# A change to a kernel

A Trainium2 kernel in raw Bass. Each change is traced through the code before it is run; then its result is given, and at the end why.

## The inputs

From the reference program:

~~~python
D_MODEL = 2048
BATCH = 1
SEQ = 256
DEPTH = 1
D_MIX = D_MODEL
SSD_WIDTH = D_MIX // 2
ATT_WIDTH = D_MIX - SSD_WIDTH
SSD_HEAD_DIM = 64
SSD_HEADS = SSD_WIDTH // SSD_HEAD_DIM
SSD_GROUPS = 2
SSD_STATE = 128
SSD_CHUNK = 128
CONV_WIDTH = 4
CONV_CH = SSD_WIDTH + 2 * SSD_GROUPS * SSD_STATE
ATT_HEAD_DIM = 64
ATT_HEADS = ATT_WIDTH // ATT_HEAD_DIM
ATT_KV_HEADS = 4
ATT_GROUP = ATT_HEADS // ATT_KV_HEADS
KV_WIDTH = ATT_KV_HEADS * ATT_HEAD_DIM
CMP_BLOCK = 32
CMP_STRIDE = 16
CMP_HIDDEN = 256
SEL_BLOCK = 64
N_SELECT = 16
WINDOW = 512
Q_BLOCK = 128
N_BRANCH = 3
ROPE_THETA = 500000.0
ROPE_DIM = ATT_HEAD_DIM // 4
D_FF = -((-8 * D_MODEL) // (3 * 256)) * 256
NORM_EPS = 1e-6
NEG_INF = -1e30
FORCE_SCORE = 1e4
IN_WIDTHS = (SSD_WIDTH, CONV_CH, SSD_HEADS, ATT_WIDTH, KV_WIDTH, KV_WIDTH, KV_WIDTH, KV_WIDTH, KV_WIDTH, KV_WIDTH, ATT_HEADS * N_BRANCH)
D_IN = sum(IN_WIDTHS)
A_HEAD_DIM = 128
A_WIDTH = D_MODEL // 2
A_HEADS = A_WIDTH // A_HEAD_DIM
A_CHUNK = 64
def setup_inputs(seed=0):
    out = dict(first_inputs(seed))
    for name, value in second_inputs(seed + 1).items():
        if name != "x":
            out[name + "_2"] = value
    return out
def setup_inputs(seed=0):
    import zlib
    import numpy as np
    out = dict(_drawn_inputs(seed))
    spreads = {}
    factors = {'conv_b': 3.892,
     'cmp_pe_k': 8.0,
     'b_fox_f_2': 6.386,
     'hgrn_norm_w_2': 6.011,
     'norm_mix_post_2': 3.464,
     'norm_ffn_pre_2': 3.327,
     'norm_ffn_post_2': 4.973}
    for name, (base, spread) in spreads.items():
        noise = np.random.default_rng([zlib.crc32(name.encode()), seed]).standard_normal(out[name].shape)
        drawn = base * np.exp(spread * noise) if base else spread * noise
        out[name] = jnp.asarray(drawn.astype(out[name].dtype))
    for name, factor in factors.items():
        out[name] = (out[name] * factor).astype(out[name].dtype)
    return out
~~~

## The kernel

This version passes the check below. Parts that the changes do not touch are left out, as marked.

~~~python
import numpy as np
import concourse.bass as bass
from concourse import mybir
from contextlib import ExitStack
P = 128
D = 2048
T = 256
KT = D // P
CH = 512
FF = 5632
NCH = FF // CH
GROUPS = [(0, 4), (4, 8), (8, 11)]
NRAW = 5
NSPL = 4
# ... lines 15 to 29 left out
class Engine:
    def __init__(self, sem):
        self.sem, self.n, self.queue, self.seen = sem, 0, [], {}
    def do(self, fn, inc=True):
        self.n += inc
        self.queue.append((fn, inc))
        return (self.sem, self.n)
    def wait(self, *marks):
        for m in marks:
            if m is not None and self.seen.get(m[0].name, 0) < m[1]:
                self.seen[m[0].name] = m[1]
                self.queue.append((m, None))
    def last(self):
        return (self.sem, self.n) if self.n else None
    def play(self, eng):
        for fn, inc in self.queue:
# ... lines 46 to 51 left out
def build(nc, ins, out, tap=None):
# ... lines 53 to 58 left out
    MUL, ADD, SUB, MAX, MIN = ALU.mult, ALU.add, ALU.subtract, ALU.max, ALU.min
    ctx = ExitStack()
    with ctx:
# ... lines 62 to 66 left out
        whi = sb("whi", [P, NSPL, 1024], R)
        wlo = sb("wlo", [P, NSPL, 1024], R)
# ... lines 69 to 71 left out
        scr = sb("scr", [P, 2, D])
# ... lines 73 to 76 left out
        WN = (nc.sbuf_bytes_remaining // 4 - 64) // 2 * 2
# ... lines 78 to 82 left out
        def C(name, rows=P):
            o, w = OFF[name]
            return cst[0:rows, o:o + w]
        V = Engine(sem("s_dve"))
        A = Engine(sem("s_act"))
        E = Engine(sem("s_pe"))
        S = Engine(sem("s_sp"))
# ... lines 90 to 93 left out
        s_out = sem("s_out")
# ... lines 95 to 117 left out
        def act(o, i, f=ACT.Copy, w=(), own=True, **kw):
            A.wait(*w)
            if own:
                A.wait(A.last())
            return A.do(lambda e: e.activation(o, i, f, **kw))
        def tt(o, a, b, op, w=(), own=True):
            V.wait(*w)
            if own:
                V.wait(V.last())
            return V.do(lambda e: e.tensor_tensor(o, a, b, op))
# ... lines 128 to 144 left out
        def tp(o, i, inc=False, w=()):
            E.wait(*w)
            k = i.shape[0]
            return E.do(lambda e: e.transpose(o, i, C("ident")[0:k, 0:k]), inc)
# ... lines 149 to 166 left out
        def item(name, src, kind, ks, ncols, opnd="x", rawonly=False):
            items.append(dict(name=name, src=src, kind=kind, ks=ks, nc=ncols, op=opnd, raw=rawonly))
        def kpairs(a, b):
            return [[k, k + 1] for k in range(a, b, 2)]
        w_in1, w_n1, cmp1, w_outd, gu1, dn1 = (ins[n] for n in ("w_in1", "w_n1", "cmp1", "w_out1", "gu1", "dn1"))
        names = ["k", "q0", "q1", "v", "c", "x0", "x1", "x2", "z0", "z1"]
        kinds = dict(k="feat", q="feat", v="tok", c="feat", x="feat", z="tok")
        for n, nm in enumerate(names):
            item("1" + nm, w_in1[n], kinds[nm[0]], kpairs(0, KT), CH)
            if nm == "v":
                item("1g", w_n1, "thin", [list(range(KT))], 64)
            if nm == "x0":
                item("1mk", cmp1[0], "cmp", [list(range(4 * u, 4 * u + 4)) for u in range(4)], 256, rawonly=True)
                item("1mv", cmp1[1], "cmp", [list(range(4 * u, 4 * u + 4)) for u in range(4)], 256, rawonly=True)
        for c in range(4):
            item(f"1oa{c}", w_outd[c][4:8], "tok", kpairs(0, 8), CH, "h")
        for c in range(4):
            item(f"1os{c}", w_outd[c][0:4], "tok", kpairs(8, 16), CH, "h")
        def ffn_items(b, gu, dn):
            for g, (c0, c1) in enumerate(GROUPS):
                for c in range(c0, c1):
                    item(f"{b}fg{c}", gu[0][c], "tok", kpairs(0, KT), CH)
                    item(f"{b}fu{c}", gu[1][c], "tok", kpairs(0, KT), CH)
                for c in range(4):
                    item(f"{b}fd{g}_{c}", dn[c][2 * c0:2 * c1], "tok", kpairs(0, 4 * (c1 - c0)), CH, "h")
        ffn_items(1, gu1, dn1)
        w_in2 = ins["w_in2"]
        names = (["af0", "af1", "aq0", "aq1", "ai0", "ai1", "ag0", "ag1", "bq0", "bq1", "bk0", "bk1", "bv0", "bv1"]
                 + [f"ga{c}" for c in range(4)] + [f"gb{c}" for c in range(4)])
        for n, nm in enumerate(names):
            item("2" + nm, w_in2[n], "feat" if nm[:2] in ("af", "aq", "bq", "bk") else "tok", kpairs(0, KT), CH)
            if nm == "bv1":
                item("2bf", ins["w_n2"], "thin", [list(range(KT))], 8)
        for c in range(4):
            item(f"2ua{c}", ins["w_up"][0][c], "tok", kpairs(0, 8), CH)
        for c in range(4):
            item(f"2ub{c}", ins["w_up"][1][c], "tok", kpairs(8, 16), CH)
        for c in range(4):
            item(f"2o{c}", ins["w_o"][c], "tok", kpairs(0, KT), CH, "h")
        ffn_items(2, ins["gu2"], ins["dn2"])
        units = []
        for it in items:
# ... lines 209 to 215 stand in the diff
                if j >= NRAW:
                    old = units[j - NRAW]
                    if "freed" not in old:
                        return
                    S.wait(*old["freed"])
                u = units[j]
                slot = j % NRAW
                S.queue.append((lambda e, u=u, slot=slot: e.dma_start(raw[:, slot, 0:u["n"]], u["src"]).then_inc(s_raw[slot], 16), False))
                u["landed"] = (s_raw[slot], 16 * (j // NRAW + 1))
                state["dma"] += 1
        split_free = [None] * NSPL
        def pump_split(upto):
            while state["split"] <= min(upto, len(units) - 1):
                j = state["split"]
                state["split"] += 1
                u = units[j]
# ... lines 232 to 239 stand in the diff
                lo = tt(wlo[:, s, 0:n], raw[:, r, 0:n], whi[:, s, 0:n].bitcast(F), SUB, w=(hi, split_free[s]), own=False)
                u["hi"], u["lo"] = hi, lo
                split_free[s] = None
                u["freed"] = (hi, lo)
                pump_dma()
        pair_free = [[], []]
        opnd_ready = {"x": [None] * KT, "h": [None] * KT}
        opnds = {"x": (xhi, xlo), "h": (hhi, hlo)}
        later = []
        def due(n):
            for t in [t for t in later if t[0] <= n]:
                later.remove(t)
                t[1]()
        pe_units = [0]
        pair_at = [0]
        held = []
        def run_item(it, evac, defer=False):
            pair = pair_at[0] % 2
            pair_at[0] += 1
            banks = [ps[:, 2 * pair, :], ps[:, 2 * pair + 1, :]]
            hi_t, lo_t = opnds[it["op"]]
            nU = len(it["ks"])
            ncol = it["nc"]
            for ui in range(nU):
                gi = it["first"] + ui
                u = units[gi]
                pump_split(gi + NSPL - 1)
                pump_dma()
                if ui == 0:
                    E.wait(*pair_free[pair])
                if it["raw"]:
                    E.wait(u["landed"])
                    w4 = raw[:, gi % NRAW, 0:u["n"]].rearrange("p (k n) -> p k n", n=ncol)
                    kv = 0 if it["name"] == "1mk" else 1
                    for kk, k in enumerate(u["ks"]):
                        last = mm(banks[0][0:60, 0:256], flat[:, kv, k, :], w4[:, kk, :], start=(k == 0), stop=(k == 15),
                                  inc=(kk == len(u["ks"]) - 1), w=flat_ready if kk == 0 else ())
# ... lines 277 to 332 left out
        def flush():
            for t in list(later):
                later.remove(t)
                t[1]()
# ... lines 337 to 347 left out
        ones = C("OS")[:, 0:128]
        class Row:
            def __init__(self, width, chunks):
                self.width, self.parts, self.rs, self.m = width, small(2, chunks), small(2), None
            def add(self, tb, c, src, w):
                self.m = act(junk[:, 0:src.shape[1]], src, ACT.Square, accum_out=self.parts[:, tb, c:c + 1], w=w)
            def finish(self):
                p, r = self.parts, self.rs
                m = self.m
                if p.shape[2] > 1:
                    m = vdo(lambda e: e.reduce_sum(r, p, AX), w=(m,))
                else:
                    m = vcopy(r, p[:, :, 0], w=(m,))
                m = ts(r, r, 1.0 / self.width, EPS, MUL, ADD, w=(m,))
                m = act(r, r, ACT.Sqrt, w=(m,))
                self.m = vdo(lambda e: e.reciprocal(r, r), w=(m,))
                return self.m
        def warm(src, w=()):
            act(junk[:, 1:2], src, ACT.Sqrt, w=w)
        RB2 = RB[:, :].unsqueeze(1).to_broadcast([P, 2, T])
        def spread(rs, w):
# ... lines 369 to 373 left out
            for tb in range(2):
                m = mm(pb[:, tb * 128:tb * 128 + 128], rsq[:, tb, :], C("ident"), inc=(tb == 1), w=(m,))
# ... lines 376 to 379 left out
        def evac_split(dst, k, pb, m, wcols, prior):
            hi_t, lo_t = opnds[dst]
            A.wait(*prior)
            V.wait(*prior)
            if wcols is None:
# ... lines 385 to 387 left out
            else:
                for j in range(2):
                    hi = act(hi_t[:, k + j, :], pb[:, j * 256:j * 256 + 256], w=(m,), scale=wcols(k + j), own=False)
                for j in range(2):
                    lo = stt(lo_t[:, k + j, :], pb[:, j * 256:j * 256 + 256], wcols(k + j), hi_t[:, k + j, :].bitcast(F), MUL, SUB, w=(hi,))
            opnd_ready[dst][k] = opnd_ready[dst][k + 1] = (hi, lo)
            return (hi, lo)
        def tiles_T(dst, k, col, marks, wcols=None, prior=(), src=scr):
            b = B.get()
            pb = B.ap(b)
            for j in range(2):
                for tb in range(2):
                    m = tp(pb[:, j * 256 + tb * 128:j * 256 + tb * 128 + 128], src[:, tb, col + j * 128:col + j * 128 + 128],
                           inc=(j == 1 and tb == 1), w=marks)
            ms = evac_split(dst, k, pb, m, wcols, prior)
            B.put(b, *ms)
            return m
        G = W_(8192, 2, CH)
        Hb = W_(8192 + 1024, 2, CH)
        bcw = W_(WN - 512 - 2048, D)
        bc_n = [0]
        def load_bcw(i, marks):
            def go():
                S.wait(*marks)
                S.queue.append((lambda e: e.dma_start(bcw, ins["wb"][i]).then_inc(s_bc, 16), False))
# ... lines 413 to 416 left out
        def ffn(b, acc_first, row, done, side=None, before=()):
            dst = h if b == 1 else scr
            def ev_gate(it, banks, last):
                ms = []
                for tb in range(2):
                    ms.append(act(G[:, tb, :], banks[tb], ACT.Silu, w=(last, fst.get("g_free"), row.m) + tuple(before), scale=row.rs[:, tb:tb + 1]))
                fst["g"] = ms[-1]
                return ms
            def ev_up(it, banks, last):
# ... lines 426 to 431 left out
                def transposes():
                    for j in range(0, 4, 2):
                        fst["h_free"] = tiles_T("h", 4 * (c - g0) + j, j * 128, (ms[-1],), prior=(fst.get("down"),), src=Hb)
                later.append((pe_units[0] + 2, transposes))
                return ms
            def ev_down(it, banks, last):
                c = int(it["name"].split("_")[1])
# ... lines 439 to 466 left out
        hid = W_(15232, 2, 2, 60)
# ... lines 468 to 474 left out
        hidT = W_(19536, 2, 256)
# ... lines 476 to 489 left out
        R1 = {}
# ... lines 491 to 528 left out
        def rope(src, dst, ntile, ready):
            pend = None
            for t in list(range(0, ntile, 2)) + [None]:
                if pend is not None:
                    b, m, p = pend
                    rv = RT[:, 0:512].rearrange("p (a b) -> p a b", a=2)
                    tt(dst[:, p:p + 2, :], src[:, p:p + 2, :], bc(C("cos"), 1, [P, 2, T]), MUL, w=ready)
                    m = tt(rv, B.ap(b).rearrange("p (a b) -> p a b", a=2), bc(C("sin"), 1, [P, 2, T]), MUL, w=(m,), own=False)
                    B.put(b, m)
                    R1["rope"] = tt(dst[:, p:p + 2, :], dst[:, p:p + 2, :], rv, ADD)
                if t is not None:
                    b = B.get()
                    m = mm(B.ap(b), C("perm"), src[:, t:t + 2, :].rearrange("p a b -> p (a b)"), inc=True, w=ready)
                    pend = (b, m, t)
                yield
        def attend(tasks):
# ... lines 545 to 550 left out
            for i in range(n + 5):
# ... lines 552 to 565 left out
                if 1 <= i < n + 1:
# ... lines 567 to 569 left out
                    mk = C("cm")[:, 256 - Kn:256]
                    V.wait(t["sm"], sx_free[j % 2])
                    for r in range(t["nh"]):
                        t["sx"] = V.do(lambda e, r=r, pb=pb, mn=mn, mk=mk, Kn=Kn, sc=t["scale"], sx=sx: e.tensor_tensor_reduce(
                            out=sx[:, r * Kn:r * Kn + Kn], in0=pb[:, r * Kn:r * Kn + Kn], in1=mk, scale=-sc, scalar=3e38,
# ... lines 575 to 603 left out
        def att_o(tb, hh):
            return scr[:, tb, 1024 + hh * 512:1024 + hh * 512 + 512].rearrange("p (h d) -> p h d", h=8)
        def attention1():
            E.wait(R1["rope"], R1["1v"])
            tasks = []
            def task(tb, hh, br, g, r0, nh, first, lastt):
# ... lines 610 to 612 left out
                    for r in range(nh):
                        m = mm(pb[:, r * Kn:r * Kn + Kn], qr[p0:p0 + 64, (g // 2) * 4 + r0 + r, tb * 128:tb * 128 + 128],
                               kr[p0:p0 + 64, br * 2 + g // 2, 0:Kn], inc=(r == nh - 1))
                    return m
                def values(po, pt):
                    for r in range(nh):
                        for kb in range(nb):
                            q = r * nb + kb
                            c = (4 * (g % 2) + r0 + r) * 64
                            m = mm(po[:, c:c + 64], pt[:, q * 128:q * 128 + 128], vt[:, kb, br * 256 + g * 64:br * 256 + g * 64 + 64],
                                   start=(kb == 0), stop=(kb == nb - 1), inc=(r == nh - 1 and kb == nb - 1))
                    return m
                t = dict(Kn=Kn, nh=nh, scale=0.125, scores=scores, values=values, new=first)
                if lastt:
                    n0 = len(tasks) + 1 - 8 // nh
                    def fin(po, pv, pm):
                        w8 = wgt[:, 0:8].rearrange("p (a b) -> p a b", b=nh)
                        z8 = zsum[:, n0:n0 + 8 // nh, 0:nh]
                        vdo(lambda e: e.reciprocal(w8, z8), w=(pm, R1["1g"]))
                        gv = gs[:, tb, :].rearrange("p (h b) -> p h b", b=3)[:, 8 * hh:8 * hh + 8, br + 1]
                        tt(wgt[:, 0:8], wgt[:, 0:8], gv, MUL)
                        o = att_o(tb, hh)
                        pv_ = po.rearrange("p (h d) -> p h d", h=8)
                        if br == 0:
                            tt(o, pv_, bc(wgt[:, 0:8], 2, [P, 8, 64]), MUL, w=(pv,))
                        else:
                            rt = RT[:, 0:512].rearrange("p (h d) -> p h d", h=8)
                            m = tt(rt, pv_, bc(wgt[:, 0:8], 2, [P, 8, 64]), MUL, w=(pv,))
                            tt(o, o, rt, ADD)
                    t["fin"] = fin
                tasks.append(t)
            for tb in range(2):
                nh = 4 if tb == 0 else 2
                for hh in range(2):
                    for br in range(2):
                        part = [(g, r0) for g in (2 * hh, 2 * hh + 1) for r0 in range(0, 4, nh)]
                        for x, (g, r0) in enumerate(part):
                            task(tb, hh, br, g, r0, nh, x == 0, x == len(part) - 1)
# ... lines 651 to 657 stand in the diff
            w2v = C("w2v").rearrange("p (a b) -> p a b", a=2)
            for ht in range(2):
                m = mm(pb[:, 0:60], w2k[:, ht, :], hid[:, 0, ht, :], start=(ht == 0), stop=(ht == 1), inc=(ht == 1), w=hs)
            a = act(kcT, pb[:, 0:60], w=(m,))
            B.put(b, a)
            for ht in range(2):
                vcopy(hrep[:, ht, :].rearrange("p (g r i) -> p g r i", g=4, r=4),
                      hid[:, 1, ht, :].rearrange("p (g i) -> p g i", g=4).unsqueeze(2).to_broadcast([P, 4, 4, 15]), w=hs)
            mh = V.last()
            for gp in range(2):
                b = B.get()
                pb = B.ap(b)
                for ht in range(2):
                    m = mm(pb[0:120, 0:64], hrep[:, ht, gp * 120:gp * 120 + 120], w2v[:, ht, :],
                           start=(ht == 0), stop=(ht == 1), inc=(ht == 1), w=(mh,))
                m = tt(BD[0:120, gp, :].rearrange("p (c d) -> p c d", c=8), bc(pb[0:120, 0:64], 1, [120, 8, 64]),
                       bc(C("bd", 120), 2, [120, 8, 64]), MUL, w=(m,))
                B.put(b, m)
            mbd = m
            mt = E.last()
            yield
            for tb in range(2):
                bs = [B.get(), B.get()]
                for par in range(2):
                    for g2 in range(2):
                        for r in range(4):
                            p0, g = par * 64, 2 * g2 + par
                            m = mm(B.ap(bs[par])[:, (4 * g2 + r) * 15:(4 * g2 + r) * 15 + 15], qf[p0:p0 + 64, g2 * 4 + r, tb * 128:tb * 128 + 128],
                                   kcT[p0:p0 + 64, g * 15:g * 15 + 15], inc=(g2 == 1 and r == 3), w=(a,))
                yield
                s = SX[:, 0:240].rearrange("p (h i) -> p h i", i=15)
                s4 = SX[:, 0:240].rearrange("p (a b c) -> p a b c", a=2, b=2)
                e = PMs[0][:, 0:240].rearrange("p (h i) -> p h i", i=15)
                cadd = C("cadd")[:, tb * 15:tb * 15 + 15]
                cmul = C("cmul")[:, tb * 15:tb * 15 + 15]
                for par in range(2):
                    ml = act(s4[:, :, par, :], B.ap(bs[par])[:, 0:120].rearrange("p (a c) -> p a c", a=2), w=(m,), scale=0.125)
                    B.put(bs[par], ml)
# ... lines 696 to 702 left out
                m = vdo(lambda e_: e_.reciprocal(t16a, t16a))
                gv = gs[:, tb, :].rearrange("p (h b) -> p h b", b=3)[:, :, 0]
                mw = tt(t16a, t16a, gv, MUL, w=(m, R1["1g"]))
                m = tt(e, e, bc(cmul, 1, [P, 16, 15]), MUL, w=(m,))
                yield
                b = B.get()
                pb = B.ap(b)
                for gp in range(2):
                    mt = tp(pb[0:120, gp * 128:gp * 128 + 128], PMs[0][:, gp * 120:gp * 120 + 120], inc=(gp == 1), w=(m,))
                m = act(PTs[0][0:120, 0:256], pb[0:120, 0:256], w=(mt,))
                B.put(b, m)
                yield
                for gp in range(2):
                    b = B.get()
                    pb = B.ap(b)
                    mo = mm(pb, PTs[0][0:120, gp * 128:gp * 128 + 128], BD[0:120, gp, :], inc=True, w=(m, mbd))
                    rt = RT[:, 0:512].rearrange("p (h d) -> p h d", h=8)
                    m2 = tt(rt, pb.rearrange("p (h d) -> p h d", h=8), bc(t16a[:, 8 * gp:8 * gp + 8], 2, [P, 8, 64]), MUL, w=(mo, mw))
                    B.put(b, m2)
                    tt(att_o(tb, gp), att_o(tb, gp), rt, ADD, w=(m2,))
                yield
        def flatten():
            pes = [C("pek"), C("pev")]
            for kv in range(2):
                for par in range(2):
                    p0 = par * 64
                    for jp in range(2):
                        for q in range(2):
                            for hq in range(2):
                                src = ckv[p0:p0 + 64, kv * 2 + hq, :].rearrange("p (i j) -> p i j", j=16)
                                c0 = (2 * hq + par) * 15
                                o = flat[jp * 64:jp * 64 + 64, kv, 8 * q:8 * q + 8, c0:c0 + 15]
                                i_ = src[:, q:q + 15, jp:16:2].rearrange("p i j -> p j i")
                                pe = pes[kv][p0:p0 + 64, 16 * q + jp:16 * q + 16:2].unsqueeze(2).to_broadcast([64, 8, 15])
                                m = tt(o, i_, pe, ADD, w=(R1["1c"],), own=False)
                    if kv == 1 and par == 1:
                        flat_ready.append(m)
# ... lines 740 to 746 stand in the diff
                for ht in range(2):
                    mt = tp(pb[:, ht * 60:ht * 60 + 60], hidT[0:60, kv, ht * 128:ht * 128 + 128], inc=(ht == 1), w=(m,))
                R1[it["name"]] = a = act(hid[:, kv, :, :], pb[:, 0:120].rearrange("p (a b) -> p a b", a=2), w=(mt,))
                B.put(b, a)
            later.append((pe_units[0] + 2, transposes))
            return [m]
        def ev_v(it, banks, last):
            ms = [act(vt[:, tb, :], banks[tb], w=(last, rowA.m), scale=rowA.rs[:, tb:tb + 1]) for tb in range(2)]
            R1[it["name"]] = ms[-1]
            return ms
        def ev_thin(then):
            def ev(it, banks, last):
                n = it["nc"]
                m = act(thin[0:n, :], banks[0][0:n, 0:T], w=(last,))
                def go():
                    b = B.get()
                    pb = B.ap(b)
                    for tb in range(2):
                        mt = tp(pb[:, tb * 64:tb * 64 + n], thin[0:n, tb * 128:tb * 128 + 128], inc=(tb == 1), w=(m,))
                    B.put(b, *then(it, [pb[:, 0:64], pb[:, 64:128]], mt))
                later.append((pe_units[0] + 2, go))
                return [m]
            return ev
        def ev_g1(it, banks, last):
            ms = []
            for tb in range(2):
                m = act(gs[:, tb, :], banks[tb][:, 16:64], ACT.Sigmoid, w=(last, rowA.m), scale=rowA.rs[:, tb:tb + 1])
            for tb in range(2):
                ms.append(stt(dt[:, tb, :], banks[tb][:, 0:16], rowA.rs[:, tb:tb + 1], C("dtb"), MUL, ADD, w=(m,)))
            d32 = dt.rearrange("p a b -> p (a b)")
            R1["1g"] = V.last()
            def then(m):
                e = act(ec[:, 0:16], C("alog"), ACT.Exp)
                m = ts(ec[:, 0:16], ec[:, 0:16], -1.0, None, MUL, w=(e,))
                R1["dt"] = tt(aa, dt, bc(ec[:, 0:16], 1, [P, 2, 16]), MUL, w=(m,))
            softplus(d32, d32, 32, (V.last(),), False, then)
            return ms
        def ev_conv(it, banks, last):
            n = int(it["name"][-1])
            ms = []
            cw = C("convw")
# ... lines 788 to 791 left out
            def taps(j):
                if j < 4:
                    t = n * 4 + j
                    first[j] = R1["tap0"] = act(xT[:, t, :], CT[:, j, :], ACT.Identity, scale=cw[:, t * 4 + 3:t * 4 + 4],
                                                bias=C("convb")[:, t:t + 1], w=(ms[1],), own=False)
# ... lines 797 to 806 left out
        def ev_z(it, banks, last):
            n = int(it["name"][-1])
            ms = [act(sz[:, tb, n * 512:n * 512 + 512], banks[tb], ACT.Silu, w=(last, rowA.m), scale=rowA.rs[:, tb:tb + 1]) for tb in range(2)]
# ... lines 810 to 821 left out
        def attention_T():
            R1["attended"] = marks = (V.last(), A.last(), E.last())
            yield
            for k in range(0, 8, 2):
                tiles_T("h", k, 1024 + k * 128, marks, prior=marks)
                yield
        def ssd():
# ... lines 829 to 832 left out
            for t in range(0, 12, 4):
                m = act(xT[:, t:t + 4, :], xT[:, t:t + 4, :], ACT.Silu, w=(R1["taps", 2],), own=False)
# ... lines 835 to 857 left out
            mm(pb[:, 0:16], C("OS")[:, 128:256], aa[:, 0, :], w=(R1["dt"],))
            m = mm(pb[:, 16:32], C("U"), aa[:, 1, :], inc=True)
# ... lines 860 to 885 left out
            mcb = tt(cbm, pb.rearrange("p (a b) -> p a b", a=4), bc(C("U"), 1, [P, 4, 128]), MUL, w=(m,))
            B.put(b, mcb)
            yield
            dsk = bc(C("dsk"), 2, [P, 16, 64])
# ... lines 890 to 895 left out
            mu, seg, me, mk, va, obs, segb = {}, {}, {}, {}, {}, {}, {}
            for i in range(-1, n + 5):
                if 0 <= i - 1 < n:
                    j = i - 1
                    b = segb[j]
                    me[j] = act(EE[:, j % 2, :, :], B.ap(b).rearrange("p (a b) -> p a b", a=4), ACT.Exp, w=(seg[j], mk.get(j - 2)), own=False)
                    B.put(b, me[j])
                if 0 <= i < n:
                    b = B.get()
                    segb[i] = b
                    seg[i] = mm(B.ap(b), C("OS")[:, 128:256], UA[:, i % 2, :, :].rearrange("p a b -> p (a b)"), inc=True, w=(mu[i],))
                if i >= 4 and i - 4 < n and part[i - 4][2] == 1:
# ... lines 908 to 912 left out
                    o = scr[:, c, g * 512:g * 512 + 512]
                    m = tt(o, yv, sz[:, c, g * 512:g * 512 + 512], MUL, w=(m, R1[f"1z{g}"]))
                    rowS.add(c, g, o, (m,))
                    if c == 1:
                        R1["yg", g] = m
                        if g == 1:
                            rowS.finish()
                if 0 <= i - 2 < n:
                    j = i - 2
                    g, c, _ = part[j]
                    mk[j] = tt(MM[:, j % 2, :, :], EE[:, j % 2, :, :], bc(cbm[:, 2 * c + g, :], 1, [P, 4, 128]), MUL,
                               w=(me[j], va.get(j - 2), mcb))
                if i + 1 < n:
                    g, c, hq = part[i + 1]
                    h0 = 8 * g + 4 * hq
                    mu[i + 1] = tt(UA[:, (i + 1) % 2, :, :], bc(C("U"), 1, [P, 4, 128]), bc(aa[:, c, h0:h0 + 4], 2, [P, 4, 128]), MUL,
                                   w=(seg.get(i - 1),))
                if 0 <= i - 3 < n:
# ... lines 931 to 934 left out
                    for r in range(4):
                        hd = 8 * g + 4 * hq + r
                        va[j] = mm(B.ap(obs[g, c])[:, (4 * hq + r) * 64:(4 * hq + r) * 64 + 64], MM[:, j % 2, r, :],
                                       xd[:, c, hd * 64:hd * 64 + 64], inc=(r == 3), w=(mk[j], mx))
                if i in (8, 12):
                    g = i == 12
                    for k in range(4 * g, 4 * g + 4, 2):
                        tiles_T("h", 8 + k, k * 128, (R1["yg", g],), wcols=lambda kk: C("snw")[:, kk - 8:kk - 7], prior=(R1["yg", g],))
# ... lines 943 to 950 left out
        DD = W_(S0 + 9728, 4, T)
# ... lines 952 to 956 left out
        def lower_bounds():
            l0, l1 = C("lb0"), C("lb1")
# ... lines 959 to 1012 left out
        gsil = scr[:, :, 1024:2048]
        def hgrn():
            E.wait(R1["2ai1"])
            for hg in range(2):
# ... lines 1017 to 1036 left out
                for li, m_ in enumerate(seq):
# ... lines 1038 to 1058 left out
                    elif m_ == 0:
                        for c in range(2):
                            B.put(bs[c], tt(AM[:, 4 * c:4 * c + 4, :], B.ap(bs[c]).rearrange("p (a b) -> p a b", a=4),
                                            bc(C("lev")[:, 0:128], 1, [P, 4, 128]), MUL, w=(m, am_free)))
                    else:
                        lix = 1 + LEVELS.index(m_)
                        mask = C("lev")[:, lix * 128:lix * 128 + 128].bitcast(I32)
# ... lines 1066 to 1087 left out
                for c in range(2):
                    pb = B.ap(bs[c])
                    pv = pb.rearrange("p (h d) -> p h d", h=4)
                    sq = DD.rearrange("p a b -> p (a b)")[:, 512 * c:512 * c + 512].rearrange("p (h d) -> p h d", h=4)
                    t4 = t16a[:, 4 * c:4 * c + 4]
                    a = act(sq, pv, ACT.Square, w=(m, V.last()))
                    vdo(lambda e, t4=t4, sq=sq: e.reduce_sum(t4, sq, AX), w=(a,))
# ... lines 1095 to 1097 left out
                    o = scr[:, c, h0 * 128:h0 * 128 + 512].rearrange("p (h d) -> p h d", h=4)
# ... lines 1099 to 1101 left out
            for c in range(2):
                R1["oa"] = tt(scr[:, c, 0:1024], scr[:, c, 0:1024], gsil[:, c, :], MUL, w=(R1["2ag1"],))
# ... lines 1104 to 1110 left out
        def ev_bf(it, banks, last):
            ms = []
            for tb in range(2):
                ms.append(stt(lf[:, tb, :], banks[tb][:, 0:8], rsB[:, tb:tb + 1], C("bfox"), MUL, ADD, w=(last, R1["rsB"])))
# ... lines 1115 to 1118 left out
        def fox():
# ... lines 1120 to 1127 left out
            def task(tb, h0, nh, first, lastt):
# ... lines 1129 to 1133 left out
                def prep(free):
                    m = tt(L0, bc(C("U"), 1, [P, nh, 128]), bc(lf[:, tb, h0:h0 + nh], 2, [P, nh, 128]), MUL, w=(free, R1["2bf"]))
# ... lines 1136 to 1138 left out
                def scores(pb):
                    for r in range(nh):
                        o = pb[:, r * Kn:r * Kn + Kn]
                        mm(o, bq[:, h0 + r, tb * 128:tb * 128 + 128], bk[:, h0 + r, 0:Kn], start=True, stop=False)
                        if tb:
                            mm(o[:, 0:128], LU[:, 1, r, :], C("OS")[:, 128:256], start=False, stop=False, w=lu)
                        m = mm(o, LU[:, 0, r, :], C("OS")[:, 256 - Kn:256], start=False, stop=True, inc=(r == nh - 1), w=lu)
# ... lines 1146 to 1154 left out
                t = dict(Kn=Kn, nh=nh, scale=1.0, prep=prep, scores=scores, values=values, new=first)
                if lastt:
                    n0, hq = len(tasks) + 1 - 4 // nh, h0 // 4
                    def fin(po, pv, pm):
# ... lines 1159 to 1161 left out
                        o = scr[:, tb, 1024 + hq * 512:1024 + hq * 512 + 512].rearrange("p (h d) -> p h d", h=4)
# ... lines 1163 to 1175 left out
                s_ = W[:, n * 1024 + tb * 512:n * 1024 + tb * 512 + 512]
                ms.append(tt(s_, s_, banks[tb], MUL, w=(last, R1[f"2ga{n}"])))
            return ms
        def ev_ub(it, banks, last):
            n = int(it["name"][-1])
            ms = []
            for tb in range(2):
                sa = W[:, n * 1024 + tb * 512:n * 1024 + tb * 512 + 512]
                s_ = W[:, 4096 + n * 1024 + tb * 512:4096 + n * 1024 + tb * 512 + 512]
                o = scr[:, tb, n * 512:n * 512 + 512]
                m = tt(s_, s_, banks[tb], MUL, w=(last, R1[f"2gb{n}"]))
                ms.append(m)
                R1[f"mg{n}"] = tt(o, s_, sa, ADD, w=(m, R1["o_T"]))
            def transposes():
                for j in range(0, 4, 2):
                    tiles_T("h", 4 * n + j, n * 512 + j * 128, (R1[f"mg{n}"],), prior=(R1[f"mg{n}"],))
            later.append((pe_units[0] + 2, transposes))
            return ms
        def ev_acc(dst, add, row=None):
            def ev(it, banks, last):
                n = int(it["name"][-1])
                ms = []
                for tb in range(2):
                    o = dst[:, tb, n * 512:n * 512 + 512]
                    ms.append(tt(o, o, banks[tb], ADD, w=(last,)) if add else act(o, banks[tb], w=(last,)))
                    if row is not None:
                        row.add(tb, n, o, (ms[-1],))
                R1["acc"] = ms[-1]
                if add:
                    V.wait(ms[-1])
                return ms
            return ev
        def ev_os(it, banks, last):
            n = int(it["name"][-1])
            ms = []
            for tb in range(2):
                o = h[:, tb, n * 512:n * 512 + 512]
                ms.append(stt(o, banks[tb], rowS.rs[:, tb:tb + 1], o, MUL, ADD, w=(last, rowS.m)))
# ... lines 1214 to 1225 stand in the diff
                later.append((pe_units[0] + delay, go))
            else:
                go()
        rowA, rowS, rowF, rowX, rowY, rowP, rowZ = Row(D, 4), Row(1024, 2), Row(D, 4), Row(D, 4), Row(D, 4), Row(D, 4), Row(D, 4)
        rowG = Row(D, 4)
        fwn = small(16)
        xt = scr[:, :, :].rearrange("p a b -> p (a b)").rearrange("p (k t) -> p k t", k=KT)
        n_c = [0]
        def load(sem_, o, i):
            n_c[0] += 1
            S.queue.append((lambda e: e.dma_start(o, i).then_inc(sem_, 16), False))
        pieces = [(0, 2), (2, 4), (4, 8), (8, 12), (12, 16)]
        s_xt = [sem(f"s_xt{i}") for i in range(5)]
        def load_xt(i):
            a, z = pieces[i]
            load(s_xt[i], xt[:, a:z, :], ins["xT"][:, a:z, :])
        vdo(lambda e: e.memset(junk[:, 0:1], 1.0))
        warm(junk[:, 0:1], (V.last(),))
        load(s_c, cst[:, 0:NPAR], ins["cst"][:, 0:NPAR])
        load_xt(0)
        pump_dma(1)
        load_xt(1)
        pump_dma(2)
        load_xt(2)
        pump_dma(4)
        load_xt(3)
        pump_dma(5)
        load_xt(4)
        A.wait((s_c, 16))
        V.wait((s_c, 16))
        def x_tiles(q):
            for k in range(*pieces[q]):
                w = C("anw")[:, k:k + 1]
                hi = act(xhi[:, k, :], xt[:, k, :], w=((s_xt[q], 16),), scale=w, own=False)
                lo = stt(xlo[:, k, :], xt[:, k, :], w, xhi[:, k, :].bitcast(F), MUL, SUB, w=(hi, (s_xt[q], 16)), own=False)
                opnd_ready["x"][k] = (hi, lo)
        def start_side():
            yield
            x_tiles(2)
            yield
            x_tiles(3)
            yield
            for tb in range(2):
                load(s_x, h[:, tb, :], ins["x"][tb])
            x_tiles(4)
            yield
            load(s_k, cst[:, NPAR:], ins["cst"][:, NPAR:])
            for _ in range(5):
                yield
            for tb in range(2):
                for c in range(4):
                    rowA.add(tb, c, h[:, tb, c * 512:c * 512 + 512], ((s_x, 32),))
                yield
            rowA.finish()
            yield
            E.wait((s_k, 16))
            V.wait((s_k, 16))
            A.wait((s_k, 16))
# ... lines 1284 to 1289 stand in the diff
        run(["1k"], ev_feat(kraw, None), side, defer=True)
        run(["1q0"], ev_feat(qf, None), side)
        for _ in side:
            pass
        assert not held
        run(["1q1"], ev_feat(qf, None), rope(kraw, kr, 4, (R1["1k"],)))
        run(["1v"], ev_v, rope(qf, qr, 8, (R1["1q1"],)))
        run(["1g"], ev_thin(ev_g1))
        att = attention1()
        run(["1c"], ev_feat(ckv, None), att)
        side = both(att, flatten())
        run(["1x0"], ev_conv, side)
        run(["1mk", "1mv"], ev_cmp, att)
        def second():
            yield from att
            yield from compressed()
            yield from attention_T()
            yield from ssd()
        side = second()
        run(["1x1", "1x2"], ev_conv, side)
        run(["1z0", "1z1"], ev_z, side)
        while opnd_ready["h"][7] is None:
            next(side)
        run([f"1oa{c}" for c in range(4)], ev_acc(h, True), side)
        before = (V.last(), A.last(), E.last())
        run([f"1os{c}" for c in range(4)], ev_os)
        mb = load_bcw(0, before)
        def done1(c, m):
            chunk_T(c, m, rowX, fwn)
        A.wait(tt(fwn, C("fnl"), C("nmp"), MUL))
        ffn(1, True, rowF, done1, before=before)
        lower_bounds()
        def x2():
            yield
            V.wait(mb)
            free = E.last()
            before = ()
            for tb in range(2):
                for c in range(4):
                    if before:
                        rowZ.add(*before)
                    o = h[:, tb, c * 512:c * 512 + 512]
                    m = stt(o, o, rowX.rs[:, tb:tb + 1], bcw[:, c * 512:c * 512 + 512], MUL, MUL, w=(rowX.m, free))
                    before = (tb, c, o, (m,))
                    yield
            rowZ.add(*before)
            yield
            m = rowZ.finish()
# ... lines 1338 to 1342 left out
            S.wait(m)
            S.queue.append((lambda e: e.dma_start(keep, h[:, :, :].rearrange("p a b -> p (a b)")).then_inc(s_keep, 16), False))
        keep = nc.dram_tensor("keep", (P, 2 * D), F, kind="Internal").ap()
        ones256 = C("OS")[:, 0:1].to_broadcast([P, T])
# ... lines 1347 to 1355 left out
        run(["2ag0", "2ag1"], ev_t1024(gsil, ACT.Silu), side)
        run(["2bq0", "2bq1"], ev_feat(bq, None, 128.0 ** -0.5), side)
        run(["2bk0", "2bk1"], ev_feat(bk, None), side)
        run(["2bv0", "2bv1"], ev_t1024(bv_), side)
        run(["2bf"], ev_thin(ev_bf), side)
        side = chain(side, fox())
        run([f"2ga{c}" for c in range(4)], ev_ga(0), side)
        run([f"2gb{c}" for c in range(4)], ev_ga(1), side)
        xdone = E.last()
        m = V.last()
        for k in range(0, 8, 2):
            tiles_T("x", k, k * 128, (R1["oa"],), wcols=lambda kk: C("hnw"), prior=(xdone,))
        for k in range(8, 16, 2):
            R1["o_T"] = tiles_T("x", k, k * 128, (R1["fox"],), prior=(xdone,))
        S.wait(R1["o_T"])
        S.queue.append((lambda e: e.dma_start(h[:, :, :].rearrange("p a b -> p (a b)"), keep).then_inc(s_keep, 16), False))
        mb = load_bcw(1, [V.last(), A.last(), E.last()])
        run([f"2ua{c}" for c in range(4)], ev_ua)
        run([f"2ub{c}" for c in range(4)], ev_ub)
        before = (V.last(), A.last(), E.last())
        def ev_o(it, banks, last):
            c = int(it["name"][-1])
            ms = []
            for tb in range(2):
                rowY.add(tb, c, banks[tb], (last,))
            sq = rowY.m
            if c == 3:
                V.wait((s_keep, 32))
                rowY.finish()
                for tb in range(2):
                    R1["post0"] = post(0, rowY, tb)
            for tb in range(2):
                ms.append(tt(scr[:, tb, c * 512:c * 512 + 512], banks[tb], bcw[:, c * 512:c * 512 + 512], MUL, w=(sq, mb)))
            return ms
        def post(c, row, tb):
            y, o = scr[:, tb, c * 512:c * 512 + 512], h[:, tb, c * 512:c * 512 + 512]
            return stt(o, y, row.rs[:, tb:tb + 1], o, MUL, ADD, w=(row.m,), own=False)
        run(["2o0", "2o1"], ev_o)
        warm(ones[:, 0:1])
        run(["2o2", "2o3"], ev_o)
# ... lines 1396 to 1425 stand in the diff
            @block.sync
            def _(e):
                S.play(e)
            @block.scalar
            def _(e):
                A.play(e)
            @block.vector
            def _(e):
                V.play(e)
            @block.tensor
            def _(e):
                E.play(e)
def constants():
    f = np.float32
    j = np.arange(128)
    c0 = OFF["ident"][0]
    c = np.zeros((128, NCST - c0), f)
    def put(name, a):
        o, w = OFF[name]
        c[:a.shape[0], o - c0:o - c0 + w] = a.reshape(a.shape[0], -1)
    put("ident", np.eye(128, dtype=f))
    put("U", (j[:, None] <= j[None, :]).astype(f))
    SU = (j[:, None] > j[None, :]).astype(f)
    put("OS", np.concatenate([np.ones((128, 128), f), SU], 1))
    d = j % 64
    perm = np.zeros((128, 128), f)
    for m in range(128):
        if d[m] < 8:
            perm[m + 8, m] = 1
        elif d[m] < 16:
            perm[m - 8, m] = 1
    put("perm", perm)
    put("cm", np.concatenate([np.zeros((128, 128), f), np.where(j[None, :] > j[:, None], f(NEG), f(0))], 1))
    lev = np.zeros((8, 128, 128), f)
    lev[0] = np.eye(128)
    for i, m in enumerate(LEVELS):
        s, t = j[:, None], j[None, :]
        lev[1 + i] = (s // (2 * m) == t // (2 * m)) & (s % (2 * m) < m) & (t % (2 * m) >= m)
# ... lines 1464 to 1491 left out
def kernel(**inputs):
# ... lines 1493 to 1496 left out
    z, xbc, dtr, q, kc, vc, ks, vs, kw, vw, gate = np.split(w, np.cumsum([1024, 1536, 16, 1024] + [256] * 6), axis=1)
# ... lines 1498 to 1501 left out
    aq, af, ai, ag, bq, bk, bv, bf, ga, gb = np.split(w2, np.cumsum([1024] * 7 + [8, 2048]), axis=1)
# ... lines 1503 to 1508 left out
        cols.append(np.concatenate([pe, pe], axis=0))
# ... lines 1510 to 1543 left out
~~~

## The check

Each version is built for the chip and then run in the instruction-level simulator with its race detector on. The run must end, and the outputs must be finite and agree with the reference within bounds. A version can fail by a data race, a semaphore race, a deadlock, NaN or inf, wrong values, a read of memory that it has not written, or a refusal by the build. The simulator fills memory that was never written with NaN and refuses most reads of bytes that still belong to an earlier tile.

## Change 1, to the kernel above

~~~diff
--- before.py
+++ after.py
@@ -209,7 +209,7 @@
             it["first"] = len(units)
             for u, ks in enumerate(it["ks"]):
                 units.append(dict(item=it, u=u, ks=ks, src=it["src"][u], n=len(ks) * it["nc"]))
-        state = dict(dma=0, split=0, nraw={})
+        state = dict(dma=0, split=0, cut=0)
         def pump_dma(upto=10 ** 9):
             while state["dma"] < min(len(units), upto):
                 j = state["dma"]
@@ -232,8 +232,8 @@
                 if u["item"]["raw"]:
                     continue
                 pump_dma()
-                s = state["nraw"].setdefault("n", 0) % NSPL
-                state["nraw"]["n"] += 1
+                s = state["cut"] % NSPL
+                state["cut"] += 1
                 u["slot"] = s
                 n, r = u["n"], j % NRAW
                 hi = act(whi[:, s, 0:n], raw[:, r, 0:n], w=(u["landed"], split_free[s]), own=False)
@@ -651,7 +651,8 @@
             yield from attend(tasks)
         def compressed():
             V.wait(A.last())
-            hs = [R1["1mk"], R1["1mv"]]
+            hs = [act(hid, hid, ACT.Silu, w=(R1["1mk"], R1["1mv"]))]
+            yield
             b = B.get()
             pb = B.ap(b)
             w2k = C("w2k").rearrange("p (a b) -> p a b", a=2)
@@ -740,7 +741,7 @@
                     yield
         def ev_cmp(it, banks, last):
             kv = 0 if it["name"] == "1mk" else 1
-            m = act(hidT[0:60, kv, :], banks[0][0:60, 0:256], ACT.Silu, w=(last,))
+            m = act(hidT[0:60, kv, :], banks[0][0:60, 0:256], w=(last,))
             def transposes():
                 b = B.get()
                 pb = B.ap(b)
@@ -1214,12 +1215,12 @@
             chunk_T(n, ms[-1], rowF, "fnw")
             return ms
         def chunk_T(n, m, row, wname, src=h, delay=1, prior=None):
+            wcol = C(wname) if isinstance(wname, str) else wname
             def go():
+                for j in range(0, 4, 2):
+                    tiles_T("x", 4 * n + j, n * 512 + j * 128, (m,), wcols=lambda k: wcol[:, k:k + 1], prior=(prior or m,), src=src)
                 for tb in range(2):
                     row.add(tb, n, src[:, tb, n * 512:n * 512 + 512], (m,))
-                for j in range(0, 4, 2):
-                    tiles_T("x", 4 * n + j, n * 512 + j * 128, (m,), wcols=lambda k: C(wname)[:, k:k + 1] if isinstance(wname, str) else wname[:, k:k + 1],
-                            prior=(prior or m,), src=src)
                 if n == 3:
                     row.finish()
             if delay:
@@ -1284,6 +1285,7 @@
             yield from spread(rowA.rs, (rowA.m,))
             yield
         x_tiles(0)
+        pump_split(0)
         x_tiles(1)
         side = start_side()
         next(side)
@@ -1396,30 +1398,35 @@
         mb2 = load_bcw(2, [V.last()])
         prior = E.last()
         def posts():
+            m = R1["post0"]
             for c in range(4):
-                if c == 0:
-                    m = R1["post0"]
-                else:
-                    post(c, rowY, 0)
-                    m = post(c, rowY, 1)
                 chunk_T(c, m, rowP, "nfp", delay=0, prior=prior)
+                if c < 3:
+                    post(c + 1, rowY, 0)
+                    m = post(c + 1, rowY, 1)
                 yield
                 if c:
                     yield
         def done2(c, m):
             for tb in range(2):
+                rowG.add(tb, c, scr[:, tb, c * 512:c * 512 + 512], (m,))
+            sq = rowG.m
+            if c == 3:
+                rowG.finish()
+                for q in range(3):
+                    send(q)
+            for tb in range(2):
                 y = scr[:, tb, c * 512:c * 512 + 512]
-                rowG.add(tb, c, y, (m,))
-                m = tt(y, y, bcw[:, c * 512:c * 512 + 512], MUL, w=(rowG.m, mb2))
+                tt(y, y, bcw[:, c * 512:c * 512 + 512], MUL, w=(sq, mb2))
+            if c == 3:
+                send(3)
+        def send(c):
+            for tb in range(2):
+                S.wait(post(c, rowG, tb))
+                S.queue.append((lambda e, tb=tb: e.dma_start(out[tb][:, c * 512:c * 512 + 512], h[:, tb, c * 512:c * 512 + 512]).then_inc(s_out, 16), False))
         side = posts()
         next(side)
         ffn(2, False, rowP, done2, side=side, before=before)
-        flush()
-        rowG.finish()
-        for c in range(4):
-            for tb in range(2):
-                S.wait(post(c, rowG, tb))
-                S.queue.append((lambda e, tb=tb, c=c: e.dma_start(out[tb][:, c * 512:c * 512 + 512], h[:, tb, c * 512:c * 512 + 512]).then_inc(s_out, 16), False))
         S.wait((s_out, 16 * 8))
         assert item_at[0] == len(items) and state["dma"] == len(units)
         with nc.Block() as block:
~~~

### Trace

1. Hunks in the diff's order.
- `state`: `nraw` dict becomes integer `cut`; indexes slots of `whi`/`wlo`.
- `compressed`: one in-place ScalarE Silu over `hid` [128,2,2,60], then a `yield`.
- `ev_cmp`: PSUM to `hidT` is now a plain Copy.
- `chunk_T`: `wcol` resolved at call time; transposes emitted before the `row.add` squares.
- Start: `pump_split(0)` between `x_tiles(0)` and `x_tiles(1)`; touches raw slot 0, `whi`/`wlo` slot 0, `s_raw[0]`.
- `posts`: `post(c + 1, ...)` moves ahead of the `yield`.
- `done2`/`send`: `rowG.finish()`, the final `post` calls and output DMAs move inside `done2`; trailing `flush()` and final loop removed; `scr`, `h`, `s_out` touched.

2. Slot counter. Old: `setdefault("n", 0) % NSPL`, then plus 1. New: `state["cut"] % NSPL`, then plus 1. Units give 0,1,2,3,0 in both, and raw units `continue` before it. It is identical.

3. Is the Silu placement legal and ordered? `hs = [act(hid, hid, ACT.Silu, w=(R1["1mk"], R1["1mv"]))]` waits both writers. Each writes `hid[:, kv, :, :]` over all 128 partitions from `pb[:, 0:120]`, so kv 0 and 1 cover the whole operand. Silu is elementwise, so applying it after the transpose gives the same numbers. Readers: `mm(..., hid[:, 0, ht, :], ..., w=hs)` and `vcopy(hrep..., w=hs)`, each carrying the new mark. The source is SBUF fp32, which is legal for ScalarE.

4. What does the added `yield` open? `V.wait(A.last())` now precedes a gap. But `act` has `own=True`, so the mark `hs` is later than everything then on A, and the `hrep` copies wait on it. ScalarE work queued in the gap comes from the projection side. The side gets one more step; the stepping code of `run_item` is left out. Later `ssd` emission only makes keys such as `R1["taps", 2]` and `R1["1z0"]` more surely present. The `1z` and `1oa` runs follow it, and the printed while loop forces `h` tile 7. Whether the last steps still fit depends on left-out lines; nothing printed says they do not.

5. `ev_cmp`: `act(hidT[0:60, kv, :], banks[0][0:60, 0:256], w=(last,))` uses the default Copy, same shapes and mark; the transpose waits `m`. It closes.

6. `chunk_T` order. Transposes read `src`, evacuated with `prior`; the squares also only read `src`, under `(m,)`. Does any writer of `src` rely on the old order? `x2` writes `h` under `w=(rowX.m, free)`: `free = E.last()` covers the transposes, and `rowX.m` comes from `finish`, after all squares. For `rowF`, `ev_gate` carries `row.m`, and down accumulation follows the gates. `C(wname)` is only an address. It closes.

7. `pump_split(0)`. Before it, `pump_dma(5)` has queued units 0 to 4. Inside, `pump_dma()` at j=5 finds unit 0 not freed and returns. `hi` waits `(s_raw[0], 16)`, `lo` waits `hi`, `u["freed"]=(hi, lo)`; then `pump_dma()` queues S waits on these and unit 5 into raw slot 0. Could S wait on something behind itself? Unit 0's DMA and all five `load_xt` pieces are earlier on S, so A reaches `hi`. There is no cycle. Later `pump_split` starts at j=1, slot 1.

8. `posts`. VectorE order before: chunk_T(0), yield, post(1), chunk_T(1). Now: chunk_T(0), post(1), yield, chunk_T(1). `post` has `own=False` and `w=(rowY.m,)`. Chunks 1 and 2 of `scr` were multiplied before `rowY.finish()`. Chunk 3 was multiplied after it, but post(3) follows chunk_T(2), whose `stt` carries no `own=False`. Its definition is left out; by the pattern of `tt` the default waits `V.last()`. That same sequence precedes post(3) on both sides, and `scr` is read earlier than before, which helps the FFN's overwrite. No fault found.

9. `done2`, trips c=0..2: two `rowG.add`, `sq = rowG.m`, then two `tt(y, y, bcw..., w=(sq, mb2))`. The multiply waits for both squares, so its in-place write is ordered after them.

10. c=3: two adds, then `rowG.finish()`, whose reduction waits for the last square, ending in the reciprocal that sets `rowG.m`. `send(0..2)`: each `post(q, rowG, tb)` waits `rowG.m`. The products of chunks 0 to 2 precede the reciprocal on V, so that wait covers them. S then waits on each post's mark before its DMA. This part holds.

11. Rest of c=3. V order is `tt(tb=0)`, `tt(tb=1)`, then `send(3)`: `post(3, tb=0)`, `post(3, tb=1)`. The waits:
- `tt(tb=0)`: `own=True`, waits the last stt of send(2).
- `tt(tb=1)`: `own=True`, waits `V.last()`, which is `tt(tb=0)`.
- `post(3, 0)`: `stt(..., w=(row.m,), own=False)`. `row.m` is the reciprocal, already in `seen`, so `Engine.wait` appends nothing. Its input `scr[:, 0, 1536:2048]` was completed by the wait in `tt(tb=1)`.
- `post(3, 1)`: again no wait. Its input `scr[:, 1, 1536:2048]` is the output of `tt(tb=1)`.

Does anything wait for `tt(tb=1)` between them? `S.wait(post(...))` goes on S's queue only. The marks of the two `tt` are thrown away. None does.

12. Does program order on VectorE serve instead? The Trainium skill's VectorE page warns that the drain does not make a same-engine read after write safe, and that the compiler treats it as needing a semaphore. It measured one intervening DVE op removing the stale read, so the chip might return right numbers; but the check orders accesses for a race detector, and an intervening instruction is no wait. In the old code the final posts followed `rowG.finish()`, whose reciprocal came after all eight products; moving chunk 3's product after `finish` lost that cover.

13. Removed `flush()`: were entries of `later` still needed? The tail of `ffn` and `ev_down` is left out, so whether `done2(3)` is called directly is not shown. Send counts: 4 chunks × 2 = 8 DMAs, 128 in all, matching `S.wait((s_out, 16 * 8))`. `send`'s `c` is its own parameter, and `tb` is bound in the lambda.

14. Weighing. Steps 2 to 10 show no fault in printed lines. Step 11 is an unordered VectorE write and read of `scr[:, 1, 1536:2048]`, present on every schedule. The lost flush is only a possibility behind unseen lines. The forecast is a data race in `send(3)`; the doubt is whether the detector flags a same-engine pair with one instruction between.

Verdict before the run: it fails with a data race (chance of passing: 17 in 100).

### Result

The version failed with a data race.

~~~text
RaceCondition: Single-core race (core 0)
READ(scr) without proper synchronization with prior op WRITE(scr) which is DVE instruction #1761, but this READ is only synchronized with DVE instructions through #1760.
Prior Instruction I-10591 : DVE TensorTensor wait:S[s_dve]>=1680 out=[dt.float32@scr_set+3584:[[4096, 128], [1, 512]]] in=[dt.float32@scr_set+3584:[[4096, 128], [1, 512]], dt.float32@W_set+21296:[[22320, 128], [1, 512]]] op=AluOpType.mult  update:S[s_dve]++1
Current Instruction I-10593 : DVE TensorScalarPtr out=[dt.float32@h_set+3584:[[4096, 128], [1, 512]]] in=[dt.float32@scr_set+3584:[[4096, 128], [1, 512]], dt.float32@sm_set+949:[[1280, 128], [1, 1]], dt.float32@h_set+3584:[[4096, 128], [1, 512]]] op0=AluOpType.mult reverse0=False op1=AluOpType.add reverse1=False apply_transpose=False is_tensor_scalar_addr=False is_scalar_tensor_tensor=True is_tensor_tensor_scan=False negate_second_output=False  update:S[s_dve]++1
~~~

## Trying a fix

Step 11 found it: #1761, I-10591, is `tt(tb=1)` on `scr` at 3584 = 2048 + 1536; I-10593 is `post(3, 1)`, synchronized only through #1760. `send(3)` needs a VectorE wait for that last product; `post` elsewhere keeps its printed cover.

~~~diff
--- before.py
+++ after.py
@@ -1420,4 +1420,5 @@
                 tt(y, y, bcw[:, c * 512:c * 512 + 512], MUL, w=(sq, mb2))
             if c == 3:
+                V.wait(V.last())
                 send(3)
         def send(c):
~~~

`V.last()` is the mark of the second chunk 3 product, so both reads in `send(3)` follow a wait that covers both products. The wait names an instruction already queued on VectorE and adds no increment, so it cannot deadlock or shift a count. The first three sends stay covered by the reciprocal. The remaining risk is a later fault behind the removed `flush()` or in left-out code; the failing read stood near the end, so that weighs little. Chance of passing: 92 in 100.

The patched version passed the check.

The run confirms the missing wait and shows no second fault; the patched version was not run on a chip. The patch cures the fault and keeps every part of the change; its one extra order is that `post(3, rowG, 0)` now also waits for the tb=1 product, which it does not read.

## Why change 1 failed

The Trainium skill's VectorE page gives the rule: VectorE program order does not make a same-engine read after write safe. Before the change, the reciprocal came after all eight products, so waiting on it covered them. On a chip the harm is unclear: the page found one intervening DVE op enough to remove the stale read, and one stands here, but that is a measurement and not a guarantee.

The trace in hindsight. Step 11 decided it: it named the pair, and its claim that the tb=0 product was already covered held as well.

The result settles step 14's doubt: the detector does flag a same-engine pair with another instruction between. The patched version also lacks the trailing `flush()` and keeps the added `yield`, so its pass settles step 13's question and step 4's for the simulator. Steps 4, 8 and 13 rested partly on left-out lines, and each said so; step 8 inferred the default wait of `stt` from the pattern of `tt`.

To carry over. When a final reduction is moved ahead of some in-place writes, recheck each later reader that waits only on that reduction's mark with `own=False`: the mark does not cover writes issued after it, and VectorE program order is not a substitute.
